# A change to a kernel

A Trainium2 kernel in raw Bass. Each change is traced through the code before it is run; then its result is given, and at the end why.

## The inputs

From the reference program:

~~~python
D_MODEL = 1024
BATCH = 1
SEQ = 512
DEPTH = 1
DEC_BATCH = 8
DEC_SEQ = 8
PAST_LEN = 1024
PAGE_SIZE = 128
C_CONV = 512
CONV_K = 31
N_HEADS = 8
N_KV = 2
HEAD_DIM = 64
HPG = N_HEADS // N_KV
CMP_BLOCK = 32
CMP_STRIDE = 16
CMP_RATIO = CMP_BLOCK // CMP_STRIDE
SEL_BLOCK = 64
N_SEL = 16
WINDOW = 512
Q_BLOCK = 128
ROPE_THETA = 10000.0
FORCE_BONUS = 1000.0
NEG_INF = -1e30
N_GROUPS = 4
EXP_PER_GROUP = 8
N_EXPERTS = N_GROUPS * EXP_PER_GROUP
TOP_K_IN_GROUP = 2
D_EXPERT = 128
EPS = 1e-6
KV_W = N_KV * HEAD_DIM
IN_SPLITS = (2 * C_CONV, N_HEADS * HEAD_DIM, KV_W, KV_W, KV_W, KV_W, KV_W, KV_W, 3 * N_HEADS, 2 * D_MODEL)
IN_COLS = sum(IN_SPLITS)
kernel_name = 'hybrid_conformer_nsa_hmoe_step'
~~~

The reference program's inputs, by name, type and shape:

~~~text
x_prompt: float32 [1, 512, 1024]
x_sample: float32 [8, 8, 1024]
cache_k_cmp: float32 [1, 80, 128, 2, 64]
cache_v_cmp: float32 [1, 80, 128, 2, 64]
cache_k_sel: float32 [1, 80, 128, 2, 64]
cache_v_sel: float32 [1, 80, 128, 2, 64]
state_k_win: float32 [1, 8, 512, 2, 64]
state_v_win: float32 [1, 8, 512, 2, 64]
state_conv: float32 [1, 8, 30, 512]
page_table: int32 [8, 8]
g_mix: float32 [1, 1024]
w_in: float32 [1, 1024, 4376]
w_dw: float32 [1, 31, 512]
b_dw: float32 [1, 512]
conv_norm_g: float32 [1, 512]
conv_norm_b: float32 [1, 512]
w_conv_out: float32 [1, 512, 1024]
w_ck1: float32 [1, 32, 64, 64]
b_ck1: float32 [1, 64]
w_ck2: float32 [1, 64, 64]
w_cv1: float32 [1, 32, 64, 64]
b_cv1: float32 [1, 64]
w_cv2: float32 [1, 64, 64]
w_nsa_out: float32 [1, 512, 1024]
w_o: float32 [1, 1024, 1024]
g_ffn: float32 [1, 1024]
w_rg: float32 [1, 1024, 4]
b_rg: float32 [1, 4]
w_re: float32 [1, 1024, 32]
b_re: float32 [1, 32]
w_gate: float32 [1, 32, 1024, 128]
w_up: float32 [1, 32, 1024, 128]
w_down: float32 [1, 32, 128, 1024]
g_final: float32 [1024]
~~~

## The kernel

This version passes the check below. Parts that the changes do not touch are left out, as marked.

~~~python
from contextlib import ExitStack
import numpy as np
import concourse.bass as bass
from concourse import mybir
F32 = mybir.dt.float32
BF16 = mybir.dt.bfloat16
I32 = mybir.dt.int32
U16 = mybir.dt.uint16
ALU = mybir.AluOpType
ACT = mybir.ActivationFunctionType
AX = mybir.AxisListType
P = 128
D = 1024
KD = D // P
SEQ, DB, DS = 512, 8, 8
NS_TOK = DB * DS
T = SEQ + NS_TOK
NT = (T + P - 1) // P
TS = [min(P, T - P * i) for i in range(NT)]
QT = SEQ // P
C = 512
CC = C // P
TAPS = 31
PAD = TAPS - 1
HD = 64
NKV = 2
HPG = 4
NH = NKV * HPG
PAST = 1024
PAGE = 128
NPG = PAST // PAGE
NPHYS = DB * NPG * 5 // 4
WIN = 512
WB = WIN // P
SELB = 64
NSELB = PAST // SELB + 1
NCP = (SEQ - 32) // 16 + 1
NCS = (PAST + DS - 32) // 16 + 1
STR_S = DB * PAST // 16
STR_P = SEQ // 16
STR = STR_S + STR_P
NE = 32
NG = 4
EPG = 8
NR = NG + NE
F = 128
EPS = 1e-6
NEG = -1e30
U0, Q0, KV0, NG0, MG0, NCOL = 0, 1024, 1536, 2304, 2328, 4376
KVN = MG0 - KV0
SLOTS = 4
J_NORM = 0
J_KV = J_NORM + KD
J_GLU = J_KV + NT
J_KT = J_GLU + 2 * CC
J_CST = J_KT + 2
J_CSO = J_CST + 1
J_MG = J_CSO + 1
J_CMP = J_MG + 2 * KD
J_CMPV = J_CMP + DB + 4
J_Q = J_CMPV + DB + 5
Q_PER = 32
J_S = J_Q + HPG * Q_PER
S_PER = 12
J_LN = J_S + (DB // 2) * S_PER
J_OUT = J_LN + 2
J_WO = J_OUT + 2 * KD
J_N2 = J_WO + NT
J_RT = J_N2 + KD
J_MOE = J_RT + 1
E_UNROLL = 4
E_PER = (2 + NT) * E_UNROLL
def build(nc, a):
    o = a["outs"]
    with ExitStack() as ctx:
        def sem(name):
            return ctx.enter_context(nc.semaphore(name))
        def sb(name, shape, dt=F32):
            return ctx.enter_context(nc.sbuf_tensor(name, shape, dt))
        ps = ctx.enter_context(nc.psum_tensor("ps", [P, SLOTS, 1024], F32))
        def slot(j):
            return ps[:, j % SLOTS, :]
        filled = [sem(f"filled{s}") for s in range(SLOTS)]
        emptied = [sem(f"emptied{s}") for s in range(SLOTS)]
        def count(j, it, per):
            return j // SLOTS if it is None else it * (per // SLOTS) + j // SLOTS
        def highest(eng, sems, wants):
            for s in range(SLOTS):
                mine = [c for slot_, c in wants if slot_ == s]
                if mine:
                    last = max(range(len(mine)), key=lambda n: mine[n][0])
                    eng.wait_ge(sems[s], mine[last][1])
        def want(j, it, per, more):
            return j % SLOTS, (j // SLOTS + more, count(j, it, per) + more)
        def claim(pe, j, it=None, per=0, after=()):
            wants = [want(x, it, per, 1) for x in after]
            if j >= SLOTS:
                wants.append(want(j, it, per, 0))
            highest(pe, emptied, wants)
        def take(eng, *jobs, it=None, per=0):
            highest(eng, filled, [want(j, it, per, 1) for j in jobs])
        def result_of(eng, *jobs, it=None, per=0):
            highest(eng, emptied, [want(j, it, per, 1) for j in jobs])
        def fill(ins, j):
            ins.then_inc(filled[j % SLOTS], 1)
        def give(ins, j):
            ins.then_inc(emptied[j % SLOTS], 1)
        class Steps:
            def __init__(self, eng, s):
                self.eng, self.s, self.n, self.base = eng, s, 0, None
            def do(self, ins):
                self.n += 1
                ins.then_inc(self.s, 1)
                self.sync()
            def mark(self, ins):
                self.n += 1
                ins.then_inc(self.s, 1)
            def sync(self):
                v = self.n if self.base is None else self.base + self.n
                self.eng.wait_ge(self.s, v)
            def begin(self, it, per):
                self.per, self.n0 = per, self.n
                self.base = it * per
            def end(self, trips):
                assert self.n - self.n0 == self.per, (self.s, self.n - self.n0)
                self.n = self.n0 + self.per * trips
                self.base = None
# ... lines 128 to 134 left out
        kcT = sb("kcT", [P, STR])
        vcS = sb("vcS", [HD, DB, P])
        vcP = sb("vcP", [32, P])
        qs = sb("qs", [P, 2, HPG, NS_TOK])
        gates = sb("gates", [P, NT, 3 * NH])
        gS = sb("gS", [P, DB // 2, 3])
        ident = sb("ident", [P, P])
# ... lines 142 to 156 left out
        gmix = sb("gmix", [P, KD])
        gffn = sb("gffn", [P, KD])
        wdw = sb("wdw", [P, CC, TAPS])
# ... lines 160 to 164 left out
        ptab = sb("ptab", [1, DB * NPG], I32)
        ss = sb("ss", [P, 3, 8])
        rs = sb("rs", [P, 3, 8])
        mhalf = sb("mhalf", [P, 8])
        ARENA = 13900
        arena = sb("arena", [P, ARENA])
        def cut(at, *shape, parts=P, base=None):
            base = arena[:, :] if base is None else base
            n = 1
            for x in shape:
                n *= x
            v = base[0:parts, at:at + n]
            if len(shape) == 2:
                v = v.rearrange("p (a b) -> p a b", b=shape[1])
            if len(shape) == 3:
                v = v.rearrange("p (a b c) -> p a b c", b=shape[1], c=shape[2])
            if len(shape) == 4:
                v = v.rearrange("p (a b c d) -> p a b c d", b=shape[1], c=shape[2], d=shape[3])
            return v
# ... lines 184 to 191 left out
        kT = cut(CC * (PAD + SEQ) + CC * DB * (PAD + DS), 2, T, base=k2)
# ... lines 193 to 199 left out
        cst = cut(0, 2, C)
        XT = cut(0, NKV, KD, STR)
        raw = [cut(8704 + 1024 * s, 4, 2 * P) for s in range(2)]
        w1 = cut(8704 + 2048, 2, KD, P)
# ... lines 204 to 210 left out
        PT = [cut(6400 + 1024 * s, 2, 512) for s in range(2)]
# ... lines 212 to 217 left out
        kraw = [cut(9440 + 1024 * s, NPG, P) for s in range(2)]
        ksT = [cut(1024 * s, NPG * P) for s in range(2)]
        vsel = [cut(2048 + 1024 * s, NPG, P) for s in range(2)]
# ... lines 221 to 225 left out
        qbd = cut(11500, 2, 2, NKV * HPG * DS)
        vst = cut(11760, 2, 3, P, parts=HD)
        kdyn = cut(9100, 2, 80)
        PW = PAST + WIN + 2 * DS + NCS
# ... lines 230 to 233 left out
        imp = cut(PW + 80, 6, NSELB, base=xT_flat)
# ... lines 235 to 255 left out
        s_const = sem("s_const")
# ... lines 257 to 264 left out
        s_pool = sem("s_pool")
        s_gates = sem("s_gates")
        s_rope = sem("s_rope")
        s_pads = sem("s_pads")
        s_kvout = sem("s_kvout")
        s_cst = sem("s_cst")
        s_cso = sem("s_cso")
# ... lines 272 to 274 left out
        s_w1 = sem("s_w1")
        s_anew = sem("s_anew")
        s_raw = [sem(f"s_raw{s}") for s in range(2)]
# ... lines 278 to 282 left out
        s_kin = [sem(f"s_kin{s}") for s in range(2)]
        s_vin = [sem(f"s_vin{s}") for s in range(2)]
        s_kw = sem("s_kw")
        s_vw = sem("s_vw")
        s_qbd = sem("s_qbd")
# ... lines 288 to 311 left out
        s_kcout = sem("s_kcout")
        s_vst = sem("s_vst")
        s_anyok = sem("s_anyok")
        s_hy = sem("s_hy")
        N_KVOUT = 4 + 4 + 2 * DB
        block = ctx.enter_context(nc.Block())
        w_in_v = a["w_in"][0].rearrange("(k p) n -> p k n", p=P)
        pool_rows = {n: a[n].rearrange("l n r g d -> (l n r) (g d)") for n in ("cache_k_cmp", "cache_v_cmp", "cache_k_sel", "cache_v_sel")}
        rows = lambda t: t[0].rearrange("b r g d -> (b r) (g d)")
        consts = [
            (gmix[:, :], a["g_mix"].rearrange("l (k p) -> p (l k)", p=P)),
# ... lines 323 to 329 left out
            (ident[:, :], a["c_ident"]), (mhalf[:, :], a["c_mhalf"]),
# ... lines 331 to 337 left out
            (ptab[:, :], a["page_table"].rearrange("b p -> (b p)").rearrange("(o n) -> o n", o=1)),
        ]
        consts += [(wdw[:, c, :], a["w_dw"][0, :, c * P:(c + 1) * P].rearrange("k p -> p k")) for c in range(CC)]
        ALL_CONST = 16 * len(consts)
        @block.sync
        def _(sp):
# ... lines 344 to 355 left out
            sp.dma_start(cst[0:120, :, :], a["state_conv"][0].rearrange("(a b) k c -> (b k) a c", a=2)).then_inc(s_cst, 16)
# ... lines 357 to 364 left out
            for s, name in enumerate(("w_ck1", "w_cv1")):
                for r in range(2):
                    sp.dma_start(w1[:, s, :, r * HD:(r + 1) * HD],
                                 a[name][0, r * 16:(r + 1) * 16].rearrange("(j q) d e -> (q d) j e", q=2)).then_inc(s_w1, 16)
            sp.wait_ge(s_const, ALL_CONST)
            sp.wait_ge(s_kcout, 32)
            for pool, own, j0 in ((pool_rows["cache_k_cmp"], o["k_cmp_p"], J_CMP), (pool_rows["cache_v_cmp"], o["v_cmp_p"], J_CMPV)):
                with sp.Fori(0, 2) as it:
                    for u in range(4):
                        take(sp, j0 - 2 + u, it=it, per=4)
                        page_of = [sp.value_load(ptab[0:1, bass.ds(it * (4 * NPG) + (u * NPG + p), 1)], min_val=0, max_val=NPHYS - 1) for p in range(NPG)]
                        for p, page in enumerate(page_of):
                            for g in range(NKV):
                                sp.dma_start(raw[u % 2][(p % 2) * 64:(p % 2) * 64 + 64, p // 2, g * P:(g + 1) * P].rearrange("r (q d) -> r q d", q=2),
                                             pool[bass.ds(page * PAGE, PAGE), g * HD:(g + 1) * HD].rearrange("(r q) d -> r q d", q=2)).then_inc(s_raw[u % 2], 16)
                take(sp, j0 + DB - 2)
                for k in range(2):
                    for g in range(NKV):
                        sp.dma_start(raw[0][:, k, g * P:(g + 1) * P].rearrange("r (q d) -> r q d", q=2),
                                     own[0, 0, k * 2 * P:(k + 1) * 2 * P, g, :].rearrange("(r q) d -> r q d", q=2)).then_inc(s_raw[0], 16)
            wqv = a["w_in"][0, :, Q0:Q0 + C].rearrange("(k p) (g c e) -> p k g c e", p=P, g=NKV, c=HPG)
            take(sp, J_CMPV + DB + 2)
            with sp.Fori(0, 2) as it:
                for u in range(2):
                    take(sp, J_Q + (u - 2) * Q_PER, it=it, per=2 * Q_PER)
                    for g in range(NKV):
                        sp.dma_start(wq[u][:, :, g * HD:(g + 1) * HD], wqv[:, :, g, bass.ds(it * 2 + u, 1), :].rearrange("p k c e -> p k (c e)")).then_inc(s_wq[u], 16)
            def k_pages(it, ahead):
                for b in range(2):
                    if ahead is not None:
                        take(sp, J_S + b, it=ahead, per=S_PER)
                    page_of = [sp.value_load(ptab[0:1, bass.ds(it * (2 * NPG) + (b * NPG + p), 1)], min_val=0, max_val=NPHYS - 1) for p in range(NPG)]
                    for p, page in enumerate(page_of):
                        sp.dma_start(kraw[b][:, p, :], pool_rows["cache_k_sel"][bass.ds(page * PAGE, PAGE), :]).then_inc(s_kin[b], 16)
            skw, svw = (a[n][0].rearrange("b (k r) g d -> r b k (g d)", r=P) for n in ("state_k_win", "state_v_win"))
            def others(it):
                take(sp, J_S - 10, it=it, per=S_PER)
                for b in range(2):
                    sp.dma_start(kwraw[:, b, :, :], skw[:, bass.ds(it * 2 + b, 1), :, :].rearrange("r b k c -> r (b k) c")).then_inc(s_kw, 16)
                for b in range(2):
                    take(sp, J_S - 2 + b, it=it, per=S_PER)
                    page_of = [sp.value_load(ptab[0:1, bass.ds(it * (2 * NPG) + (b * NPG + p), 1)], min_val=0, max_val=NPHYS - 1) for p in range(NPG)]
                    for p, page in enumerate(page_of):
                        sp.dma_start(vsel[b][:, p, :], pool_rows["cache_v_sel"][bass.ds(page * PAGE, PAGE), :]).then_inc(s_vin[b], 16)
                for b in range(2):
                    new = bass.ds(it * 2 + b, 1)
                    sp.dma_start(vst[0:DS, b, 0, :], o["v_sel_s"][0, new].rearrange("b t g d -> (b t) (g d)")).then_inc(s_vw, 16)
                    sp.dma_start(vst[0:DS, b, 1, :], o["v_win_s"][0, new, WIN - DS:WIN].rearrange("b t g d -> (b t) (g d)")).then_inc(s_vw, 16)
                    sp.dma_start(vwin[:, b, :, :], svw[:, bass.ds(it * 2 + b, 1), :, :].rearrange("r b k c -> r (b k) c")).then_inc(s_vw, 16)
            with sp.Fori(0, 1) as it:
                k_pages(it, None)
# ... lines 416 to 418 left out
            with sp.Fori(0, DB // 2 - 1) as it:
                others(it)
                k_pages(it + 1, it)
            with sp.Fori(DB // 2 - 1, DB // 2) as it:
# ... lines 423 to 464 left out
        N_SCORE = len(score_jobs)
        def on(t, i):
            return slice(0, TS[i])
        def scales(pool, st, n):
            pool.wait_ge(s_sq, NT * (n + 1))
            st.do(nc.gpsimd.tensor_scalar(rs[:, n, 0:NT], ss[:, n, 0:NT], 1.0 / D, EPS, ALU.mult, ALU.add))
            nc.gpsimd.tensor_tensor(rs[:, n, 0:NT], rs[:, n, 0:NT], mhalf[:, 0:NT], ALU.pow).then_inc(s_pow, 1)
        @block.gpsimd
        def _(pool):
# ... lines 474 to 477 left out
            pool.wait_ge(s_const, ALL_CONST)
            scales(pool, st, 0)
# ... lines 480 to 522 left out
            pool.wait_ge(s_gates, NT)
# ... lines 524 to 532 left out
            take(pool, J_S - 1)
            result_of(pool, J_CMPV + DB + 3)
            nc.gpsimd.memset(pcn, 0.0)
            st.do(nc.gpsimd.memset(qbd, 0.0))
            with pool.Fori(0, DB // 2) as it:
                st.begin(it, 6)
                take(pool, J_S + 4 - S_PER, it=it, per=S_PER)
                for s in range(2):
                    for g in range(NKV):
                        src = qs[g * HD:(g + 1) * HD, s, :, bass.ds(it * (2 * DS), 2 * DS)].rearrange("p c (b t) -> p b c t", b=2)
                        dst = qbd[g * HD:(g + 1) * HD, s, :, g * HPG * DS:(g + 1) * HPG * DS].rearrange("p b (c t) -> p b c t", t=DS)
                        st.do(nc.gpsimd.tensor_copy(dst, src))
                for s in range(2):
                    st.do(nc.gpsimd.tensor_copy(kdyn[:, :, s * DS:(s + 1) * DS], kT[:, s, bass.ds(it * (2 * DS) + SEQ, 2 * DS)].rearrange("p (b t) -> p b t", b=2)))
                nc.gpsimd.tensor_copy(kdyn[:, :, 2 * DS:2 * DS + HD], kcT[:, bass.ds(it * (2 * HD), 2 * HD)].rearrange("p (b n) -> p b n", b=2)).then_inc(s_qbd, 1)
                take(pool, J_S - 1, it=it, per=S_PER)
                nc.gpsimd.tensor_copy(vst[:, :, 2, :], vcS[:, bass.ds(it * 2, 2), :]).then_inc(s_vst, 1)
                st.end(DB // 2)
# ... lines 551 to 555 left out
        def _(act):
            for dst, src in consts:
# ... lines 558 to 584 left out
            for s, j0 in enumerate((J_CMP, J_CMPV)):
                with act.Fori(0, 2) as it:
                    for u in (0, 2):
                        take(act, j0 + u, it=it, per=4)
                        for g in range(NKV):
                            last = nc.scalar.activation(XT[:, g, :, bass.ds(it * 256 + u * 64, 64)].rearrange("p j s -> p s j"),
                                                        slot(j0 + u)[:, g * 512:(g + 1) * 512].rearrange("p (s j) -> p s j", j=KD), ACT.Copy)
                        give(last, j0 + u)
                take(act, j0 + DB)
                for g in range(NKV):
                    last = nc.scalar.activation(XT[:, g, :, STR_S:STR].rearrange("p j s -> p s j"),
                                                slot(j0 + DB)[:, g * 512:g * 512 + 256].rearrange("p (s j) -> p s j", j=KD), ACT.Copy)
                give(last, j0 + DB)
# ... lines 598 to 638 left out
            with act.Fori(0, DB // 2) as it:
                J = J_S
# ... lines 641 to 695 left out
        def _(dve):
            st = Steps(dve, s_dve)
            V = nc.vector
# ... lines 699 to 720 left out
            dve.wait_ge(s_gates, NT)
            gc = gates[:, 0, :].rearrange("p (h r) -> p h r", r=3)[:, :, 0]
            V.tensor_scalar(gc, gc, anyok[:, 0:1], None, ALU.mult).then_inc(s_anyok, 1)
            result_of(dve, J_CST)
# ... lines 725 to 735 left out
            for s, j0 in enumerate((J_CMP, J_CMPV)):
                with dve.Fori(0, 2) as it:
                    for u in (1, 3):
                        take(dve, j0 + u, it=it, per=4)
                        for g in range(NKV):
                            last = V.tensor_copy(XT[:, g, :, bass.ds(it * 256 + u * 64, 64)].rearrange("p j s -> p s j"),
                                                 slot(j0 + u)[:, g * 512:(g + 1) * 512].rearrange("p (s j) -> p s j", j=KD))
                        give(last, j0 + u)
# ... lines 744 to 762 left out
            N_STEP = 29
# ... lines 764 to 800 left out
            with dve.Fori(0, DB // 2) as it:
                st.begin(it, 12)
                J = J_S
# ... lines 804 to 825 left out
                sl = slot(J + 4).rearrange("p (b n) -> p b n", n=SELB)
                st.do(V.tensor_tensor(sl, sl, imp[:, 4, 0:NSELB - 1].unsqueeze(2).to_broadcast([P, NSELB - 1, SELB]), ALU.add))
# ... lines 828 to 893 left out
            def first_best(best, eq, x, w, idx, out):
                st.do(V.tensor_reduce(best[:, :, 0], x, AX.X, ALU.max))
                st.do(V.tensor_tensor(eq, x, wide(best, w), ALU.is_equal))
                ib = idx.unsqueeze(1).to_broadcast([P, NT, w])
                st.do(V.tensor_tensor(eq, eq, ib, ALU.mult))
                st.do(V.tensor_reduce(v3(19, 1)[:, :, 0], eq, AX.X, ALU.max))
                st.do(V.tensor_tensor(out, ib, wide(v3(19, 1), w), ALU.is_equal))
# ... lines 901 to 947 left out
        def _(pe):
            mm = nc.tensor.matmul
            tr = nc.tensor.transpose
            def norm_transposes(j0, src):
                for k in range(KD):
                    claim(pe, j0 + k)
                    for i in range(NT):
                        n = TS[i]
                        last = tr(slot(j0 + k)[:, i * P:i * P + n], src[0:n, i, k * P:(k + 1) * P], ident[0:n, 0:n])
                    fill(last, j0 + k)
            def project(j, weights, x, n_k, it=None, per=0):
                claim(pe, j, it, per)
                for lo, hi in ((0, 512), (512, T)):
                    for k in range(n_k):
                        last = mm(slot(j)[:, lo:hi], weights(k), x[:, k, lo:hi], start=k == 0, stop=k == n_k - 1)
                fill(last, j)
            pe.wait_ge(s_const, ALL_CONST)
            pe.wait_ge(s_xs, NT)
            norm_transposes(J_NORM, xs)
            for k in range(KD - 4, KD):
# ... lines 968 to 985 left out
            pe.wait_ge(s_cst, 16)
# ... lines 987 to 992 left out
            claim(pe, J_CSO)
# ... lines 994 to 1003 left out
            for s, j0 in enumerate((J_CMP, J_CMPV)):
                per = 16 * 2 * NPG
                n0 = (4 * per + 64) * s
                n1 = 4 * per * s
                with pe.Fori(0, 2) as it:
                    for u in range(4):
                        pe.wait_ge(s_raw[u % 2], it * (2 * per) + ((u // 2 + 1) * per + (n1 if u % 2 else n0)))
                        claim(pe, j0 + u, it, 4)
                        for g in range(NKV):
                            for b in range(4):
                                last = tr(slot(j0 + u)[:, g * 512 + b * P:g * 512 + (b + 1) * P],
                                          raw[u % 2][:, b, g * P:(g + 1) * P], ident[:, :])
                        fill(last, j0 + u)
                pe.wait_ge(s_raw[0], n0 + 4 * per + 64)
                claim(pe, j0 + DB)
                for g in range(NKV):
                    for b in range(2):
                        last = tr(slot(j0 + DB)[:, g * 512 + b * P:g * 512 + (b + 1) * P],
                                  raw[0][:, b, g * P:(g + 1) * P], ident[:, :])
                fill(last, j0 + DB)
                pe.wait_ge(s_w1, 64)
# ... lines 1025 to 1027 left out
                for g in range(NKV):
                    for k in range(KD):
                        last = mm(slot(j0 + DB + 1)[:, g * 512:(g + 1) * 512], w1[:, s, k, :], XT[:, g, k, 0:STR_S], start=k == 0, stop=k == KD - 1)
                fill(last, j0 + DB + 1)
                claim(pe, j0 + DB + 2)
                for g in range(NKV):
                    for k in range(KD):
                        last = mm(slot(j0 + DB + 2)[:, g * STR_P:(g + 1) * STR_P], w1[:, s, k, :], XT[:, g, k, STR_S:STR], start=k == 0, stop=k == KD - 1)
# ... lines 1036 to 1056 left out
            with pe.Fori(0, 2) as it2:
                for u2 in range(2):
                    W = 2 * Q_PER
# ... lines 1060 to 1111 left out
            with pe.Fori(0, DB // 2) as it:
                J = J_S
                for b in range(2):
                    pe.wait_ge(s_kin[b], it * (16 * NPG) + 16 * NPG)
# ... lines 1116 to 1128 left out
                S = slot(J + 3)
# ... lines 1130 to 1167 left out
                for b in range(2):
                    pe.wait_ge(s_vin[b], it * (16 * NPG) + 16 * NPG)
                    claim(pe, J + 10 + b, it, S_PER)
                    cols = slice(b * 64, b * 64 + 64)
                    O = slot(J + 10 + b)[:, 0:64]
# ... lines 1173 to 1231 left out
WEIGHTS = ("x_prompt x_sample cache_k_cmp cache_v_cmp cache_k_sel cache_v_sel state_k_win state_v_win state_conv page_table g_mix "
           "w_in w_dw b_dw conv_norm_g conv_norm_b w_conv_out w_ck1 b_ck1 w_ck2 w_cv1 b_cv1 w_cv2 w_nsa_out w_o g_ffn w_rg b_rg "
           "w_re b_re w_gate w_up w_down g_final").split()
KVP, KVS = (1, 1, SEQ, NKV, HD), (1, DB, DS, NKV, HD)
OUTS = [("y_prompt", (1, SEQ, D)), ("y_sample", (DB, DS, D)),
# ... lines 1237 to 1239 left out
def constants():
    f = np.float32
    def bf16(x):
        return (np.ascontiguousarray(x, f).view(np.uint32) >> 16).astype(np.uint16)
    pos = np.concatenate([np.arange(SEQ), np.tile(PAST + np.arange(DS), DB)]).astype(f)
# ... lines 1245 to 1247 left out
    def by_row(x):
        full = np.zeros((NT * P, 32), f)
        full[:T] = x
        return np.ascontiguousarray(full.reshape(NT, P, 32).transpose(1, 0, 2))
# ... lines 1252 to 1271 left out
    return {
# ... lines 1273 to 1275 left out
        "c_jidx": np.tile(np.arange(1, NSELB + 1, dtype=f), (P, 1)), "c_bonus": bonus,
        "c_anyok": (q >= 31).astype(f)[:, None], "c_ones": np.full((P, P), 1.0 / C, f), "c_mhalf": np.full((P, 8), -0.5, f),
        "c_cosT": np.ascontiguousarray(np.tile(cos.T, (4, 1))), "c_sinT": np.ascontiguousarray(np.tile(sin.T, (4, 1))),
# ... lines 1279 to 1281 left out
def kernel(**inputs):
# ... lines 1283 to 1286 left out
    for name, x in list((n, np.ascontiguousarray(inputs[n])) for n in WEIGHTS) + list(constants().items()):
        arrays[name] = x
        args[name] = nc.dram_tensor(name, x.shape, mybir.dt.from_np(x.dtype), kind="ExternalInput").ap()
    args["gscratch"] = nc.dram_tensor("gscratch", (NS_TOK, 3 * NH), F32).ap()
    args["outs"] = {name: nc.dram_tensor("out_" + name, shape, F32, kind="ExternalOutput").ap() for name, shape in OUTS}
# ... lines 1292 to 1295 left out
~~~

## The check

Each version is built for the chip and then run in the instruction-level simulator with its race detector on. The run must end, and the outputs must be finite and agree with the reference within bounds. A version can fail by a data race, a semaphore race, a deadlock, NaN or inf, wrong values, a read of memory that it has not written, or a refusal by the build. The simulator fills memory that was never written with NaN and refuses most reads of bytes that still belong to an earlier tile.

## Change 1, to the kernel above

~~~diff
--- before.py
+++ after.py
@@ -54,7 +54,8 @@
 J_GLU = J_KV + NT
 J_KT = J_GLU + 2 * CC
 J_CST = J_KT + 2
-J_CSO = J_CST + 1
+J_WDW = J_CST + 1
+J_CSO = J_WDW + 1
 J_MG = J_CSO + 1
 J_CMP = J_MG + 2 * KD
 J_CMPV = J_CMP + DB + 4
@@ -162,7 +163,9 @@
         cnb = sb("cnb", [P, CC])
         b1 = sb("b1", [HD, 2])
         w2 = sb("w2", [HD, 2, HD])
-        ptab = sb("ptab", [1, DB * NPG], I32)
+        pidx = sb("pidx", [P, DB // 2 + 2 * DB], I32)
+        gidx = sb("gidx", [P, DB // 2 + 2 * DB], I32)
+        pmod = sb("pmod", [P, 2])
         ss = sb("ss", [P, 3, 8])
         rs = sb("rs", [P, 3, 8])
         mhalf = sb("mhalf", [P, 8])
@@ -197,10 +200,11 @@
         rtmp = cut(9216 + 2 * T, 2, 2, NKV, 32)
         cso = cut(9216 + 2 * T + 256, 2, C)
         anew = cut(11648, CC, NS_TOK)
+        wdr = cut(1024, C, parts=TAPS)
         cst = cut(0, 2, C)
         XT = cut(0, NKV, KD, STR)
-        raw = [cut(8704 + 1024 * s, 4, 2 * P) for s in range(2)]
-        w1 = cut(8704 + 2048, 2, KD, P)
+        raw = [cut(8704 + 2048 * s, 16, P) for s in range(2)]
+        w1 = cut(8704 + 4096, KD, P)
         upper = cut(0, NKV, STR, parts=HD, base=oT_flat)
         pre = cut(2 * STR, NKV, STR, parts=HD, base=oT_flat)
         wq = [cut(11776 + 1024 * s, KD, P) for s in range(2)]
@@ -253,6 +257,7 @@
         wdn = [cut(3072 * s + 2048, D) for s in range(4)]
         sil = [cut(T * s, T, base=oT_flat) for s in range(2)]
         hid = [cut(T * s + 2 * T, T, base=oT_flat) for s in range(2)]
+        s_first = sem("s_first")
         s_const = sem("s_const")
         s_x = sem("s_x")
         s_wkv = sem("s_wkv")
@@ -264,6 +269,7 @@
         s_act = sem("s_act")
         s_pool = sem("s_pool")
         s_gates = sem("s_gates")
+        s_idx = sem("s_idx")
         s_rope = sem("s_rope")
         s_pads = sem("s_pads")
         s_kvout = sem("s_kvout")
@@ -316,10 +322,10 @@
         N_KVOUT = 4 + 4 + 2 * DB
         block = ctx.enter_context(nc.Block())
         w_in_v = a["w_in"][0].rearrange("(k p) n -> p k n", p=P)
-        pool_rows = {n: a[n].rearrange("l n r g d -> (l n r) (g d)") for n in ("cache_k_cmp", "cache_v_cmp", "cache_k_sel", "cache_v_sel")}
+        strides_of = {n: a[n].rearrange("l n (s r) g d -> (l n s) (r g d)", r=16) for n in ("cache_k_cmp", "cache_v_cmp")}
+        quads_of = {n: a[n].rearrange("l n (s r) g d -> (l n s) (r g d)", r=4) for n in ("cache_k_sel", "cache_v_sel")}
         rows = lambda t: t[0].rearrange("b r g d -> (b r) (g d)")
         consts = [
-            (gmix[:, :], a["g_mix"].rearrange("l (k p) -> p (l k)", p=P)),
             (gffn[:, :], a["g_ffn"].rearrange("l (k p) -> p (l k)", p=P)),
             (bdw[:, :], a["b_dw"].rearrange("l (c p) -> p (l c)", p=P)),
             (cng[:, :], a["conv_norm_g"].rearrange("l (c p) -> p (l c)", p=P)),
@@ -327,7 +333,6 @@
             (b1[:, 0:1], a["b_ck1"].rearrange("l e -> e l")),
             (b1[:, 1:2], a["b_cv1"].rearrange("l e -> e l")),
             (w2[:, 0, :], a["w_ck2"][0]), (w2[:, 1, :], a["w_cv2"][0]),
-            (ident[:, :], a["c_ident"]), (mhalf[:, :], a["c_mhalf"]),
             (cosT[:, :], a["c_cosT"]), (sinT[:, :], a["c_sinT"]),
             (cosR[:, :, :], a["c_cosR"]), (sinR[:, :, :], a["c_sinR"]),
             (identb[:, :].bitcast(U16), a["c_identb"]), (causal[:, :].bitcast(U16), a["c_causal"]),
@@ -335,10 +340,14 @@
             (perm[:, :], a["c_perm"]), (hsum[:, :], a["c_hsum"]), (ovl[:, :], a["c_ovl"]),
             (jidx[:, :], a["c_jidx"]), (bonus[:, :], a["c_bonus"]), (anyok[:, :], a["c_anyok"]),
             (onesC[:, :], a["c_ones"]),
-            (ptab[:, :], a["page_table"].rearrange("b p -> (b p)").rearrange("(o n) -> o n", o=1)),
+            (pmod[:, :], a["c_pmod"]),
         ]
-        consts += [(wdw[:, c, :], a["w_dw"][0, :, c * P:(c + 1) * P].rearrange("k p -> p k")) for c in range(CC)]
+        pt = a["page_table"]
+        idx_loads = [(pidx[n * 64:(n + 1) * 64, r:r + 1], pt[2 * r + n, :].unsqueeze(1).to_broadcast([NPG, 8]).unsqueeze(2)) for n in range(2) for r in range(DB // 2)]
+        quad_pt = pt.rearrange("b (h p) -> p (b h)", h=2)
+        idx_loads += [(pidx[n * 32:(n + 1) * 32, DB // 2:], quad_pt[n:n + 1, :].to_broadcast([32, 2 * DB])) for n in range(4)]
         ALL_CONST = 16 * len(consts)
+        firsts = [(ident[:, :], a["c_ident"]), (mhalf[:, :], a["c_mhalf"]), (gmix[:, :], a["g_mix"].rearrange("l (k p) -> p (l k)", p=P))]
         @block.sync
         def _(sp):
             for i in range(QT):
@@ -353,6 +362,7 @@
                     col = U0 + half * C + c * P
                     sp.dma_start(wring[n % 4], w_in_v[:, :, col:col + P]).then_inc(s_wring[n % 4], 16)
             take(sp, J_NORM + KD - 1)
+            sp.dma_start(wdr, a["w_dw"][0]).then_inc(s_cst, 16)
             sp.dma_start(cst[0:120, :, :], a["state_conv"][0].rearrange("(a b) k c -> (b k) a c", a=2)).then_inc(s_cst, 16)
             with sp.Fori(0, 4) as it:
                 for u in range(4):
@@ -362,26 +372,12 @@
             sp.wait_ge(s_cso, 16 * (1 + DB))
             sp.wait_ge(s_anew, CC)
             sp.wait_ge(s_rope, NT)
-            for s, name in enumerate(("w_ck1", "w_cv1")):
+            for name, j0 in (("w_ck1", J_CMP), ("w_cv1", J_CMPV)):
+                if j0 == J_CMPV:
+                    take(sp, J_CMP + DB + 2)
                 for r in range(2):
-                    sp.dma_start(w1[:, s, :, r * HD:(r + 1) * HD],
+                    sp.dma_start(w1[:, :, r * HD:(r + 1) * HD],
                                  a[name][0, r * 16:(r + 1) * 16].rearrange("(j q) d e -> (q d) j e", q=2)).then_inc(s_w1, 16)
-            sp.wait_ge(s_const, ALL_CONST)
-            sp.wait_ge(s_kcout, 32)
-            for pool, own, j0 in ((pool_rows["cache_k_cmp"], o["k_cmp_p"], J_CMP), (pool_rows["cache_v_cmp"], o["v_cmp_p"], J_CMPV)):
-                with sp.Fori(0, 2) as it:
-                    for u in range(4):
-                        take(sp, j0 - 2 + u, it=it, per=4)
-                        page_of = [sp.value_load(ptab[0:1, bass.ds(it * (4 * NPG) + (u * NPG + p), 1)], min_val=0, max_val=NPHYS - 1) for p in range(NPG)]
-                        for p, page in enumerate(page_of):
-                            for g in range(NKV):
-                                sp.dma_start(raw[u % 2][(p % 2) * 64:(p % 2) * 64 + 64, p // 2, g * P:(g + 1) * P].rearrange("r (q d) -> r q d", q=2),
-                                             pool[bass.ds(page * PAGE, PAGE), g * HD:(g + 1) * HD].rearrange("(r q) d -> r q d", q=2)).then_inc(s_raw[u % 2], 16)
-                take(sp, j0 + DB - 2)
-                for k in range(2):
-                    for g in range(NKV):
-                        sp.dma_start(raw[0][:, k, g * P:(g + 1) * P].rearrange("r (q d) -> r q d", q=2),
-                                     own[0, 0, k * 2 * P:(k + 1) * 2 * P, g, :].rearrange("(r q) d -> r q d", q=2)).then_inc(s_raw[0], 16)
             wqv = a["w_in"][0, :, Q0:Q0 + C].rearrange("(k p) (g c e) -> p k g c e", p=P, g=NKV, c=HPG)
             take(sp, J_CMPV + DB + 2)
             with sp.Fori(0, 2) as it:
@@ -389,37 +385,21 @@
                     take(sp, J_Q + (u - 2) * Q_PER, it=it, per=2 * Q_PER)
                     for g in range(NKV):
                         sp.dma_start(wq[u][:, :, g * HD:(g + 1) * HD], wqv[:, :, g, bass.ds(it * 2 + u, 1), :].rearrange("p k c e -> p k (c e)")).then_inc(s_wq[u], 16)
-            def k_pages(it, ahead):
-                for b in range(2):
-                    if ahead is not None:
-                        take(sp, J_S + b, it=ahead, per=S_PER)
-                    page_of = [sp.value_load(ptab[0:1, bass.ds(it * (2 * NPG) + (b * NPG + p), 1)], min_val=0, max_val=NPHYS - 1) for p in range(NPG)]
-                    for p, page in enumerate(page_of):
-                        sp.dma_start(kraw[b][:, p, :], pool_rows["cache_k_sel"][bass.ds(page * PAGE, PAGE), :]).then_inc(s_kin[b], 16)
             skw, svw = (a[n][0].rearrange("b (k r) g d -> r b k (g d)", r=P) for n in ("state_k_win", "state_v_win"))
             def others(it):
                 take(sp, J_S - 10, it=it, per=S_PER)
                 for b in range(2):
                     sp.dma_start(kwraw[:, b, :, :], skw[:, bass.ds(it * 2 + b, 1), :, :].rearrange("r b k c -> r (b k) c")).then_inc(s_kw, 16)
-                for b in range(2):
-                    take(sp, J_S - 2 + b, it=it, per=S_PER)
-                    page_of = [sp.value_load(ptab[0:1, bass.ds(it * (2 * NPG) + (b * NPG + p), 1)], min_val=0, max_val=NPHYS - 1) for p in range(NPG)]
-                    for p, page in enumerate(page_of):
-                        sp.dma_start(vsel[b][:, p, :], pool_rows["cache_v_sel"][bass.ds(page * PAGE, PAGE), :]).then_inc(s_vin[b], 16)
+                take(sp, J_S - 1, it=it, per=S_PER)
                 for b in range(2):
                     new = bass.ds(it * 2 + b, 1)
                     sp.dma_start(vst[0:DS, b, 0, :], o["v_sel_s"][0, new].rearrange("b t g d -> (b t) (g d)")).then_inc(s_vw, 16)
                     sp.dma_start(vst[0:DS, b, 1, :], o["v_win_s"][0, new, WIN - DS:WIN].rearrange("b t g d -> (b t) (g d)")).then_inc(s_vw, 16)
                     sp.dma_start(vwin[:, b, :, :], svw[:, bass.ds(it * 2 + b, 1), :, :].rearrange("r b k c -> r (b k) c")).then_inc(s_vw, 16)
-            with sp.Fori(0, 1) as it:
-                k_pages(it, None)
             sp.wait_ge(s_kvout, 16 * N_KVOUT)
             take(sp, J_S - 1)
             sp.dma_start(wco, a["w_conv_out"][0].rearrange("(c p) n -> p c n", p=P)).then_inc(s_wout, 16)
-            with sp.Fori(0, DB // 2 - 1) as it:
-                others(it)
-                k_pages(it + 1, it)
-            with sp.Fori(DB // 2 - 1, DB // 2) as it:
+            with sp.Fori(0, DB // 2) as it:
                 others(it)
             sp.wait_ge(s_conv, 2 * CC * TAPS)
             for c in range(HPG):
@@ -469,14 +449,28 @@
             pool.wait_ge(s_sq, NT * (n + 1))
             st.do(nc.gpsimd.tensor_scalar(rs[:, n, 0:NT], ss[:, n, 0:NT], 1.0 / D, EPS, ALU.mult, ALU.add))
             nc.gpsimd.tensor_tensor(rs[:, n, 0:NT], rs[:, n, 0:NT], mhalf[:, 0:NT], ALU.pow).then_inc(s_pow, 1)
+        def spread(copy, how, j, u, it):
+            for q in range(2):
+                for g in range(NKV):
+                    v = slot(j)[g * HD:(g + 1) * HD, :].rearrange("p (k q s) -> p k q s", q=2, s=P)[:, :, q, :]
+                    k0 = (u % 2) * (KD // 2)
+                    last = copy(XT[q * HD:(q + 1) * HD, g, k0:k0 + KD // 2, bass.ds(it * (2 * P) + (u // 2) * P, P)], v, *how)
+            return last
+        def spread_own(copy, how, j):
+            for q in range(2):
+                for g in range(NKV):
+                    v = slot(j)[g * HD:(g + 1) * HD, 0:512].rearrange("p (k q s) -> p k q s", q=2, s=STR_P)[:, :, q, :]
+                    last = copy(XT[q * HD:(q + 1) * HD, g, :, STR_S:STR], v, *how)
+            return last
         @block.gpsimd
         def _(pool):
             st = Steps(pool, s_pool)
             nc.gpsimd.memset(ss[:, :, :], 1.0).then_inc(s_pads, 1)
             nc.gpsimd.memset(aP[:, :, 0:PAD], 0.0).then_inc(s_pads, 1)
             nc.gpsimd.memset(pre, 0.0).then_inc(s_pads, 1)
+            pool.wait_ge(s_first, 16 * len(firsts))
+            scales(pool, st, 0)
             pool.wait_ge(s_const, ALL_CONST)
-            scales(pool, st, 0)
             for i in range(NT):
                 result_of(pool, J_KV + i)
                 r = on(h, i)
@@ -520,6 +514,12 @@
                 pool.dma_start(o[name][0, :, 0:WIN - DS].rearrange("b r g d -> b (r g d)"),
                                a[st_name][0, :, DS:WIN].rearrange("b r g d -> b (r g d)")).then_inc(s_moved, 16)
             pool.dma_start(o["conv_s"][0, :, 0:PAD - DS, :], a["state_conv"][0, :, DS:PAD, :]).then_inc(s_moved, 16)
+            for dst, src in idx_loads:
+                with nc.allow_non_contiguous_dma(reason="a few words"):
+                    pool.dma_start(dst, src).then_inc(s_idx, 16)
+            pool.wait_ge(s_idx, 16 * len(idx_loads))
+            nc.gpsimd.tensor_scalar(gidx[:, 0:DB // 2], pidx[:, 0:DB // 2], float(PAGE // 16), pmod[:, 0:1], ALU.mult, ALU.add)
+            st.do(nc.gpsimd.tensor_scalar(gidx[:, DB // 2:], pidx[:, DB // 2:], float(PAGE // 4), pmod[:, 1:2], ALU.mult, ALU.add))
             pool.wait_ge(s_gates, NT)
             pool.dma_start(a["gscratch"], gates[S64, QT, :]).then_inc(s_gsw, 16)
             pool.wait_ge(s_gsw, 16)
@@ -530,30 +530,59 @@
             pool.dma_start(o["conv_p"][0, 0], cso[0:PAD, 0, :]).then_inc(s_cso, 16)
             for b in range(DB):
                 pool.dma_start(o["conv_s"][0, b, PAD - DS:PAD, :], cso[b * DS:(b + 1) * DS, 1, :]).then_inc(s_cso, 16)
+            take(pool, J_MG + 2 * KD - 1)
+            pool.wait_ge(s_cso, 16 * (1 + DB))
+            pool.wait_ge(s_kcout, 32)
+            for name, own, j0 in (("cache_k_cmp", o["k_cmp_p"], J_CMP), ("cache_v_cmp", o["v_cmp_p"], J_CMPV)):
+                for r in range(DB // 2):
+                    if r >= 2:
+                        take(pool, j0 + 2 * r - 3)
+                    elif j0 == J_CMPV:
+                        take(pool, J_CMP + DB - r)
+                    pool.indirect_dma_start(raw[r % 2].rearrange("p a b -> p (a b)"), None, strides_of[name],
+                                            bass.IndirectOffsetOnAxis(ap=gidx[:, r:r + 1], axis=0)).then_inc(s_raw[r % 2], 16)
+                take(pool, j0 + 5)
+                pool.dma_start(raw[0][0:STR_P, :, :], own[0, 0].rearrange("(s r) g d -> s r (g d)", r=16)).then_inc(s_raw[0], 16)
+            def gather(name, dst, b, s):
+                for half in range(2):
+                    n = DB // 2 + 2 * b + half
+                    pool.indirect_dma_start(dst[:, half * 4:(half + 1) * 4, :].rearrange("p a b -> p (a b)"), None, quads_of[name],
+                                            bass.IndirectOffsetOnAxis(ap=gidx[:, n:n + 1], axis=0)).then_inc(s, 16)
+            take(pool, J_CMPV + DB + 2)
+            for b in range(2):
+                gather("cache_k_sel", kraw[b], b, s_kin[b])
             take(pool, J_S - 1)
             result_of(pool, J_CMPV + DB + 3)
             nc.gpsimd.memset(pcn, 0.0)
             st.do(nc.gpsimd.memset(qbd, 0.0))
-            with pool.Fori(0, DB // 2) as it:
-                st.begin(it, 6)
-                take(pool, J_S + 4 - S_PER, it=it, per=S_PER)
+            for pair in range(DB // 2):
+                J = J_S + S_PER * pair
+                take(pool, J + 4 - S_PER)
                 for s in range(2):
                     for g in range(NKV):
-                        src = qs[g * HD:(g + 1) * HD, s, :, bass.ds(it * (2 * DS), 2 * DS)].rearrange("p c (b t) -> p b c t", b=2)
+                        src = qs[g * HD:(g + 1) * HD, s, :, pair * 2 * DS:(pair + 1) * 2 * DS].rearrange("p c (b t) -> p b c t", b=2)
                         dst = qbd[g * HD:(g + 1) * HD, s, :, g * HPG * DS:(g + 1) * HPG * DS].rearrange("p b (c t) -> p b c t", t=DS)
                         st.do(nc.gpsimd.tensor_copy(dst, src))
                 for s in range(2):
-                    st.do(nc.gpsimd.tensor_copy(kdyn[:, :, s * DS:(s + 1) * DS], kT[:, s, bass.ds(it * (2 * DS) + SEQ, 2 * DS)].rearrange("p (b t) -> p b t", b=2)))
-                nc.gpsimd.tensor_copy(kdyn[:, :, 2 * DS:2 * DS + HD], kcT[:, bass.ds(it * (2 * HD), 2 * HD)].rearrange("p (b n) -> p b n", b=2)).then_inc(s_qbd, 1)
-                take(pool, J_S - 1, it=it, per=S_PER)
-                nc.gpsimd.tensor_copy(vst[:, :, 2, :], vcS[:, bass.ds(it * 2, 2), :]).then_inc(s_vst, 1)
-                st.end(DB // 2)
+                    st.do(nc.gpsimd.tensor_copy(kdyn[:, :, s * DS:(s + 1) * DS], kT[:, s, SEQ + pair * 2 * DS:SEQ + (pair + 1) * 2 * DS].rearrange("p (b t) -> p b t", b=2)))
+                nc.gpsimd.tensor_copy(kdyn[:, :, 2 * DS:2 * DS + HD], kcT[:, pair * 2 * HD:(pair + 1) * 2 * HD].rearrange("p (b n) -> p b n", b=2)).then_inc(s_qbd, 1)
+                take(pool, J - 1, J - 2)
+                nc.gpsimd.tensor_copy(vst[:, :, 2, :], vcS[:, pair * 2:(pair + 1) * 2, :]).then_inc(s_vst, 1)
+                for b in range(2):
+                    gather("cache_v_sel", vsel[b], 2 * pair + b, s_vin[b])
+                if pair < DB // 2 - 1:
+                    for b in range(2):
+                        take(pool, J + b)
+                        gather("cache_k_sel", kraw[b], 2 * pair + 2 + b, s_kin[b])
             pool.wait_ge(s_merged, KD)
             nc.gpsimd.memset(yacc, 0.0).then_inc(s_pads, 1)
             scales(pool, st, 1)
             scales(pool, st, 2)
         @block.scalar
         def _(act):
+            for dst, src in firsts:
+                with nc.allow_non_contiguous_dma(reason="small vectors, once"):
+                    act.dma_start(dst, src).then_inc(s_first, 16)
             for dst, src in consts:
                 with nc.allow_non_contiguous_dma(reason="small vectors, once"):
                     act.dma_start(dst, src).then_inc(s_const, 16)
@@ -586,15 +615,9 @@
                 with act.Fori(0, 2) as it:
                     for u in (0, 2):
                         take(act, j0 + u, it=it, per=4)
-                        for g in range(NKV):
-                            last = nc.scalar.activation(XT[:, g, :, bass.ds(it * 256 + u * 64, 64)].rearrange("p j s -> p s j"),
-                                                        slot(j0 + u)[:, g * 512:(g + 1) * 512].rearrange("p (s j) -> p s j", j=KD), ACT.Copy)
-                        give(last, j0 + u)
+                        give(spread(nc.scalar.activation, (ACT.Copy,), j0 + u, u, it), j0 + u)
                 take(act, j0 + DB)
-                for g in range(NKV):
-                    last = nc.scalar.activation(XT[:, g, :, STR_S:STR].rearrange("p j s -> p s j"),
-                                                slot(j0 + DB)[:, g * 512:g * 512 + 256].rearrange("p (s j) -> p s j", j=KD), ACT.Copy)
-                give(last, j0 + DB)
+                give(spread_own(nc.scalar.activation, (ACT.Copy,), j0 + DB), j0 + DB)
                 take(act, j0 + DB + 1)
                 nc.scalar.activation(upper[:, :, 0:STR_S], slot(j0 + DB + 1)[HD:P, :].rearrange("p (g n) -> p g n", g=NKV), ACT.Copy).then_inc(s_upper, 1)
                 take(act, j0 + DB + 2)
@@ -718,10 +741,12 @@
                 at = (c // 2) * 512 + (c % 2) * 240
                 last = V.tensor_copy(aS[:, c, :, 0:PAD], slot(J_CST)[:, at:at + DB * PAD].rearrange("p (b k) -> p b k", k=PAD))
             give(last, J_CST)
+            take(dve, J_WDW)
+            give(V.tensor_copy(wdw[:, :, :].rearrange("p c k -> p (c k)"), slot(J_WDW)[:, 0:CC * TAPS]), J_WDW)
             dve.wait_ge(s_gates, NT)
             gc = gates[:, 0, :].rearrange("p (h r) -> p h r", r=3)[:, :, 0]
             V.tensor_scalar(gc, gc, anyok[:, 0:1], None, ALU.mult).then_inc(s_anyok, 1)
-            result_of(dve, J_CST)
+            result_of(dve, J_CST, J_WDW)
             dve.wait_ge(s_anew, CC)
             for c in range(CC):
                 for dst, src in ((cv[:, c, 0:SEQ], aP[:, c, 0:SEQ]),
@@ -737,10 +762,7 @@
                 with dve.Fori(0, 2) as it:
                     for u in (1, 3):
                         take(dve, j0 + u, it=it, per=4)
-                        for g in range(NKV):
-                            last = V.tensor_copy(XT[:, g, :, bass.ds(it * 256 + u * 64, 64)].rearrange("p j s -> p s j"),
-                                                 slot(j0 + u)[:, g * 512:(g + 1) * 512].rearrange("p (s j) -> p s j", j=KD))
-                        give(last, j0 + u)
+                        give(spread(V.tensor_copy, (), j0 + u, u, it), j0 + u)
                 dve.wait_ge(s_pads, 3)
                 take(dve, j0 + DB + 1)
                 dve.wait_ge(s_upper, 2 * s + 1)
@@ -823,8 +845,11 @@
                 st.do(V.tensor_reduce(sv[:, 8:9], imp[:, 3, :], AX.X, ALU.max))
                 st.do(V.tensor_scalar(imp[:, 4, :], jidx[:, :], sv[:, 8:9], NEG, ALU.is_equal, ALU.mult))
                 take(dve, J + 4, it=it, per=S_PER)
-                sl = slot(J + 4).rearrange("p (b n) -> p b n", n=SELB)
-                st.do(V.tensor_tensor(sl, sl, imp[:, 4, 0:NSELB - 1].unsqueeze(2).to_broadcast([P, NSELB - 1, SELB]), ALU.add))
+                for hf in range(2):
+                    sl = slot(J + 4)[:, hf * 512:(hf + 1) * 512].rearrange("p (r b n) -> p r b n", r=4, n=16)
+                    dropped = imp[:, 4, hf * 8:(hf + 1) * 8].unsqueeze(1).unsqueeze(3).to_broadcast([P, 4, 8, 16])
+                    ins = V.tensor_tensor(sl, sl, dropped, ALU.add)
+                st.do(ins)
                 V.tensor_reduce(sv[:, 4:5], slot(J + 4), AX.X, ALU.max, negate=True)
                 st.do(V.tensor_reduce(sv[:, 5:6], snew[:, 0:DS], AX.X, ALU.max, negate=True))
                 V.tensor_tensor(sv[:, 6:7], sv[:, 4:5], sv[:, 5:6], ALU.min).then_inc(s_maxs, 1)
@@ -961,9 +986,10 @@
                     for k in range(n_k):
                         last = mm(slot(j)[:, lo:hi], weights(k), x[:, k, lo:hi], start=k == 0, stop=k == n_k - 1)
                 fill(last, j)
-            pe.wait_ge(s_const, ALL_CONST)
+            pe.wait_ge(s_first, 16 * len(firsts))
             pe.wait_ge(s_xs, NT)
             norm_transposes(J_NORM, xs)
+            pe.wait_ge(s_const, ALL_CONST)
             for k in range(KD - 4, KD):
                 result_of(pe, J_NORM + k)
             pe.wait_ge(s_wkv, 16)
@@ -983,13 +1009,17 @@
                 for i in range(NT):
                     last = tr(slot(J_KT + s)[:, i * P:i * P + TS[i]], rot[on(h, i), i, s, :], ident[on(h, i), on(h, i)])
                 fill(last, J_KT + s)
-            pe.wait_ge(s_cst, 16)
+            pe.wait_ge(s_cst, 32)
             claim(pe, J_CST)
             for c in range(CC):
                 for half in range(2):
                     at = (c // 2) * 512 + (c % 2) * 240 + half * 120
                     last = tr(slot(J_CST)[:, at:at + 120], cst[0:120, half, c * P:(c + 1) * P], ident[0:120, 0:120])
             fill(last, J_CST)
+            claim(pe, J_WDW)
+            for c in range(CC):
+                last = tr(slot(J_WDW)[:, c * TAPS:(c + 1) * TAPS], wdr[:, c * P:(c + 1) * P], ident[0:TAPS, 0:TAPS])
+            fill(last, J_WDW)
             claim(pe, J_CSO)
             for c in range(CC):
                 result_of(pe, J_GLU + 2 * c + 1)
@@ -1002,37 +1032,32 @@
                     pe.wait_ge(s_wring[u], it * 16 + 48)
                     project(J_MG + u, lambda k: wring[u][:, k, :], xT, KD, it, 4)
             for s, j0 in enumerate((J_CMP, J_CMPV)):
-                per = 16 * 2 * NPG
-                n0 = (4 * per + 64) * s
-                n1 = 4 * per * s
                 with pe.Fori(0, 2) as it:
                     for u in range(4):
-                        pe.wait_ge(s_raw[u % 2], it * (2 * per) + ((u // 2 + 1) * per + (n1 if u % 2 else n0)))
+                        n = u // 2
+                        if u % 2 == 0:
+                            pe.wait_ge(s_raw[n], it * 16 + (16 + (48 if n == 0 else 32) * s))
                         claim(pe, j0 + u, it, 4)
-                        for g in range(NKV):
-                            for b in range(4):
-                                last = tr(slot(j0 + u)[:, g * 512 + b * P:g * 512 + (b + 1) * P],
-                                          raw[u % 2][:, b, g * P:(g + 1) * P], ident[:, :])
+                        for k in range(KD):
+                            last = tr(slot(j0 + u)[:, k * P:(k + 1) * P], raw[n][:, (u % 2) * KD + k, :], ident[:, :])
                         fill(last, j0 + u)
-                pe.wait_ge(s_raw[0], n0 + 4 * per + 64)
+                pe.wait_ge(s_raw[0], 48 * (s + 1))
                 claim(pe, j0 + DB)
-                for g in range(NKV):
-                    for b in range(2):
-                        last = tr(slot(j0 + DB)[:, g * 512 + b * P:g * 512 + (b + 1) * P],
-                                  raw[0][:, b, g * P:(g + 1) * P], ident[:, :])
+                for k in range(16):
+                    last = tr(slot(j0 + DB)[:, k * STR_P:(k + 1) * STR_P], raw[0][0:STR_P, k, :], ident[0:STR_P, 0:STR_P])
                 fill(last, j0 + DB)
-                pe.wait_ge(s_w1, 64)
+                pe.wait_ge(s_w1, 32 * (s + 1))
                 for u in range(5, DB + 1):
                     result_of(pe, j0 + u)
                 claim(pe, j0 + DB + 1)
                 for g in range(NKV):
                     for k in range(KD):
-                        last = mm(slot(j0 + DB + 1)[:, g * 512:(g + 1) * 512], w1[:, s, k, :], XT[:, g, k, 0:STR_S], start=k == 0, stop=k == KD - 1)
+                        last = mm(slot(j0 + DB + 1)[:, g * 512:(g + 1) * 512], w1[:, k, :], XT[:, g, k, 0:STR_S], start=k == 0, stop=k == KD - 1)
                 fill(last, j0 + DB + 1)
                 claim(pe, j0 + DB + 2)
                 for g in range(NKV):
                     for k in range(KD):
-                        last = mm(slot(j0 + DB + 2)[:, g * STR_P:(g + 1) * STR_P], w1[:, s, k, :], XT[:, g, k, STR_S:STR], start=k == 0, stop=k == KD - 1)
+                        last = mm(slot(j0 + DB + 2)[:, g * STR_P:(g + 1) * STR_P], w1[:, k, :], XT[:, g, k, STR_S:STR], start=k == 0, stop=k == KD - 1)
                 fill(last, j0 + DB + 2)
                 pe.wait_ge(s_silu, s + 1)
                 claim(pe, j0 + DB + 3)
@@ -1112,7 +1137,7 @@
             with pe.Fori(0, DB // 2) as it:
                 J = J_S
                 for b in range(2):
-                    pe.wait_ge(s_kin[b], it * (16 * NPG) + 16 * NPG)
+                    pe.wait_ge(s_kin[b], it * 32 + 32)
                     claim(pe, J + b, it, S_PER)
                     for p in range(NPG):
                         last = tr(slot(J + b)[:, p * P:(p + 1) * P], kraw[b][:, p, :], ident[:, :])
@@ -1166,7 +1191,7 @@
                 pe.wait_ge(s_vw, it * 96 + 96)
                 pe.wait_ge(s_vst, it + 1)
                 for b in range(2):
-                    pe.wait_ge(s_vin[b], it * (16 * NPG) + 16 * NPG)
+                    pe.wait_ge(s_vin[b], it * 32 + 32)
                     claim(pe, J + 10 + b, it, S_PER)
                     cols = slice(b * 64, b * 64 + 64)
                     O = slot(J + 10 + b)[:, 0:64]
@@ -1274,7 +1299,7 @@
         "c_causal": bf16(np.where(q[None, :] <= q[:, None], 0.0, NEG)), "c_cmask": bf16(cmask),
         "c_rmask": bf16(rmask), "c_perm": perm, "c_hsum": hs, "c_ovl": ov,
         "c_jidx": np.tile(np.arange(1, NSELB + 1, dtype=f), (P, 1)), "c_bonus": bonus,
-        "c_anyok": (q >= 31).astype(f)[:, None], "c_ones": np.full((P, P), 1.0 / C, f), "c_mhalf": np.full((P, 8), -0.5, f),
+        "c_anyok": (q >= 31).astype(f)[:, None], "c_ones": np.full((P, P), 1.0 / C, f), "c_pmod": np.stack([q % 8, q % 32], 1).astype(f), "c_mhalf": np.full((P, 8), -0.5, f),
         "c_cosT": np.ascontiguousarray(np.tile(cos.T, (4, 1))), "c_sinT": np.ascontiguousarray(np.tile(sin.T, (4, 1))),
         "c_cosR": by_row(cos), "c_sinR": by_row(sin),
         "c_idx": np.concatenate([np.arange(NG, 0, -1), np.arange(EPG, 0, -1)]).astype(f)[None, :],
~~~

### Trace

1. The diff, hunk by hunk.
- `J_WDW` enters between `J_CST` and `J_CSO`; later jobs move up one PSUM slot.
- `ptab` leaves; `pidx`, `gidx` ([P,20] int32) and `pmod` ([P,2]) enter.
- Arena: `wdr` 1024..1536 on 31 partitions, `raw` 8704..12800, `w1` 12800..13824.
- New semaphores `s_first`, `s_idx`; `ident`, `mhalf`, `gmix` move to `firsts`; `wdw` leaves `consts`.
- The sync queue loses its page loads; `w1` is loaded twice.
- Pool: index arithmetic, indirect gathers into `raw`, `kraw`, `vsel`, and an unrolled pair loop.
- ACT and DVE use `spread`; DVE evacuates `J_WDW` and masks in two halves.
- PE: new waits, transposes and semaphore counts.
- `c_pmod` is a new constant.

2. Does the job shift break slot counting? `count` gives `it * (per // SLOTS) + j // SLOTS`, with per equal to 4, 12, 28, 32 or 64, so any offset works. With K = `J_KT`: CST = K+2, WDW = K+3, CSO = K+4, MG = K+5. CSO claims after K+0 is emptied, and MG+2 after WDW is emptied. DVE gives WDW after CST, before it waits for `s_gates` or `s_anew`. No cycle arises there.

3. Constants. PE waits for `s_first` at 48, which is all three DMAs, then transposes with `ident`. Does an evacuation read `gmix` unordered? Its reader takes a NORM job that PE fills after `s_first`. Pool waits for `s_first` before `mhalf`. PE waits for `s_const` before the KV jobs, so takers from there on are ordered behind the rest. Pool waits for it before the first `J_KV` work and long before `pmod`.

4. `wdw`. `wdr` and `cst` both add to `s_cst`, and PE waits for 32, both in full. `tr(slot(J_WDW)[:, c*31:...], wdr[:, c*P:...], ident[0:31,0:31])` gives [128,31], ending at column 124, inside one bank. The copy puts `w_dw[k, c*128+p]` at `wdw[p,c,k]`. `result_of(dve, J_CST, J_WDW)` orders the convolution reads printed there. The columns 1024..1536 are written after `J_NORM+7`, so the last norm transposes are over; some other tenants of that range are declared in left-out lines.

5. Indices. For r=0, n=1, partition 64+8p+k receives `pt[1,p]`; times 8, plus q%8 = k, this names the 16-row stride k of the page. For quads, partition 32n+s, column 4+2b+h receives `pt[b,4h+n]`; times 32, plus s. All values are far below 2^24, so fp32 arithmetic is exact. `s_idx` totals 16*12 = 192 and is awaited in full. `st.do` waits on the second scalar op. The Trainium skill's GPSIMD page says each core runs its queue in order, so the second's completion on all cores covers the first.

6. Is the load's shape accepted? The target is [64,1] and the source [8,8,1] with a zero step: 64 elements each side. The DMA page allows a source to repeat. Whether the builder insists on equal dimension lists is not shown, so a build risk remains here. The quad load is [32,16] on both sides.

7. Compression buffers. r=0 goes to `raw[0]`, r=1 to `raw[1]`; r=2 takes `j0+1`, the last reader of `raw[0]` in trip 0; r=3 takes `j0+3`; the own rows take `j0+5`. For V, r=0 takes `J_CMP+8`, r=1 takes `J_CMP+7`. `s_raw[0]` runs 16, 32, 48, 64, 80, 96; PE waits for 16, 32, 48, then 64, 80, 96. `s_raw[1]` runs 16, 32, 48, 64, and PE waits match. No increment of a later DMA can fill an earlier wait, since each is issued only after its predecessor was consumed.

8. Layout in `XT`. Slot column k*128+s of job u holds token (u%2)*8+k of stride s, rows (g,d). `spread` takes k = 2k'+q, giving j = (u%2)*4+k' at partitions q*64+d, which matches `w1`'s "(j q) d e -> (q d) j e". Last trip, it=1, u=3: strides 384..511, correct. The own part has 16*32 = 512 columns, split (k q s) the same way. Copies start at partition 0 or 64 on either side.

9. Is the larger `raw` and moved `w1` safe? `raw[1]` (10752..12800) covers most of `cso` (10624..11648) and `anew` (11648..11904). Pool first takes `J_MG+15`, which PE fills after the CSO transposes, then waits for all `s_cso` and for `s_kcout`. The lost `s_rope` wait is covered by PE's earlier KT transposes. `w1` ends at 13824 of 13900. The V weights wait for `J_CMP+10`, the last reader of the K weights; PE waits for 32 and 64. `wq[1]` lands on `w1` after `J_CMPV+10`, again its last reader. Earlier tenants above 12800 are not printed.

10. `kraw` is now filled after `J_CMPV+10`, earlier than the old `J_Q+32`. It covers 9440..11488, with `raw` already consumed there. The old write already overlapped later attention trips, so the repeating attention buffers cannot lie there in a passing version. `qbd` begins at 11500.

11. Pair loop. Pair 0 takes `J_S-8`; pair 3 takes `J_S+28`: the same counts as the Fori form. `vsel` waits for `J-1` and `J-2`, the previous readers. `kraw[b]` for the next pair waits for `J+b`. Each gather is two DMAs of 16, hence 32 per pair, as PE waits. Could Pool block PE? Before `take(pool, J)` Pool has issued this pair's `kraw`, `qbd`, `kdyn`, `vst` and `vsel`. For pair 3 no further gather follows. There is no circle.

12. Key order. Chunk p = 4h+r, partition 32n+s holds key (4h+n)*128+4s+r, in selection block 8h+2n+s//16. The slot column in a half is r*128+(2n+s//16)*16+s%16. The mask view (r=4, b=8, n=16) with `imp[:,4,hf*8:...]` matches. V is gathered in the same order, so products pair correctly. Each mask add stays within one bank; DVE is a strict FIFO per the Trainium skill's TensorE page, so waiting on the second add covers the first, and the step count stays 12.

13. Sync queue. `others` now takes only `J_S-1` before overwriting `vst` and `vwin`. PE matmuls complete in program order, per the same page, so job 10 has also finished. `value_load` and `ptab` have no remaining printed reader.

14. Weighing. No printed line yields a fault. The riskiest new access is the gather into `raw[1]` over `cso` and `anew`; `pool.wait_ge(s_cso, 16 * (1 + DB))` with `take(pool, J_MG + 2 * KD - 1)` closes it against the stores of `cso` and PE's reads. What remains is the [64,1] against [8,8,1] load and unseen arena tenants. The forecast is a pass.

Verdict before the run: it passes the check (chance of passing: 74 in 100).

### Result

The version failed with a data race.

~~~text
RaceCondition: Serialization hazard (Pool instruction with Q7 core 4 reading SBUF partitions 64-79 then Pool instruction with Q7 core 0 reading SBUF partitions 64-79): the earlier instruction completes at semaphore $142 >= 32 and engine Pool has only waited for $142 >= 0 when the current instruction issues; two Q7 cores both reading, or both writing, the same 16 SBUF partitions at the same time can corrupt data and hang the Pool engine (seen on trn2 hardware). Make the Pool engine wait for the earlier instruction's completion before it issues the current one.
Earlier instruction:
I-537 :  PL DMACopy out=[dt.float32@arena_set+9952:[[13900, 128], [1, 512]]] in=[dt.float32@cache_k_sel_set:[[512, 2560], [1, 512]], dt.int32@gidx_set+5:[[20, 128], [1, 1]], R[Pool_last_index_535]] queue=qPoolDynamic mode=Copy oob_is_err=True cce_op=AluOpType.bypass single_packet=False ant_dge_precooked=False  update:S[s_kin0]+=16
Current instruction:
I-552 :  PL TensorCopy wait:S[s_pool]>=39 out=[dt.float32@arena_set+901132:[[13900, 64], [64, 2], [1, 32]]] in=[dt.float32@qs_set+32768:[[512, 64], [8, 2], [64, 4], [1, 8]]]  update:S[s_pool]++1
~~~

## Trying a fix

The message's earlier instruction is the second `gather("cache_k_sel", kraw[b], ...)` for b=0: 9952 = 9440+512, index column 5, completion at `s_kin0` 32. It reads `gidx` on all partitions, so core 4 reads 64-79. The current instruction is pair 0's g=1 copy into `qbd`; its `qs` operand starts at partition 64, so core 0 reads 64-79. Pool has waited for 0 on `s_kin0`: the change moved the gathers to Pool, but only PE waits for them. `s_kin[1]` has the same gap. In later pairs the previous pair's `vsel` gathers and the look-ahead `kraw` gathers do too. Pool must wait for all of them before the copies; the pair's start lies after their issue and leaves them free to overlap until then.

~~~diff
--- before.py
+++ after.py
@@ -559,4 +559,8 @@
                 J = J_S + S_PER * pair
                 take(pool, J + 4 - S_PER)
+                for b in range(2):
+                    pool.wait_ge(s_kin[b], 32 * (pair + 1))
+                    if pair > 0:
+                        pool.wait_ge(s_vin[b], 32 * pair)
                 for s in range(2):
                     for g in range(NKV):
~~~

Each buffer receives 32 per pair, so 32*(pair+1) covers every K gather issued so far and 32*pair every V gather. All were issued before the waits, and none depends on the coming copies, so no circle arises. Later increments follow these waits. The earlier `raw` gathers are ordered through PE's waits and `J_CMPV + DB + 2`. The main risk is a second fault hidden behind the first; no buffer space changes. Chance of passing: 82 in 100.

The patched version passed the check.

The run confirms that the waits remove the hazard the message names; the patched version was not run on a chip. The patch cures the fault. "Pool must wait for all of them before the copies" is too wide: the g=0 copies start at partition 0, and only the g=1 copies need the wait. The excess is small: in the printed order only the first g=0 copy of a pair comes before a g=1 copy, and everything behind that g=1 copy on Pool's queue would be held by the needed waits anyway. The printed code shows no further place to mend.

## Why change 1 failed

The rule that decides the case is the message's own: two Q7 cores must not both read, or both write, the same 16 partitions unless the earlier instruction is known to be complete. Which core serves a partition depends on the operand's start partition, so program order on Pool does not supply that order here.

`take(pool, J_S - 1)` and `take(pool, J + 4 - S_PER)` do not help in pair 0: they cover PE jobs that come before its first `s_kin` wait.

Before the change the page loads were on the sync queue, so Pool read no `gidx`, and `st.do` waited for each of these copies.

On a chip the message reports corruption and a hang of Pool. Whether these two instructions would actually meet in time was not tried.

The trace in hindsight. Step 11 went wrong. It examined `take(pool, J)` and semaphore totals for deadlock and buffer reuse, then closed with "There is no circle". It never compared the start partitions of the new gathers' operands with those of their Pool neighbours, nor asked which Pool wait covers a gather.

Step 5 used in-order work per core, which is sound there because `st.do` waits for the second's completion on all cores. The same fact, applied at g=1, shows that the order is lost. Step 10 looked only at which arena bytes `kraw` shares with other buffers, not at which cores read `gidx`. Step 14's "No printed line yields a fault" is false. Step 6's worry about the shape was unfounded, since the build accepted the load.

The buffer, layout and count results of steps 7, 8 and 12 hold on recount, and the patched version leaves those lines as they were.

To carry over. When indirect DMAs move onto the Pool queue, compare the start partitions of their SBUF operands with those of the Pool compute instructions around them. Where two different cores would both read, or both write, the same 16 partitions, look for a Pool-side wait, direct or through another engine, that covers the earlier instruction's completion before the later one issues.
